# A change to a kernel

A Trainium2 kernel in raw Bass. Each change is traced through the code before it is run; then its result is given, and at the end why.

## The inputs

From the reference program:

~~~python
D_MODEL = 1024
BATCH = 1
SEQ = 1024
DEPTH = 1
CHUNK = 64
Q_BLOCK = 128
SGU_CHUNK = 128
HEAD_DIM = 64
D_ATTN = D_MODEL // 2
N_ATTN_HEADS = D_ATTN // HEAD_DIM
D_SGU = D_MODEL // 2
SGU_GROUP_DIM = 64
N_SGU_GROUPS = D_SGU // SGU_GROUP_DIM
D_MIX = D_ATTN + D_SGU
D_IN = 3 * D_ATTN + N_ATTN_HEADS + 2 * D_SGU
D_FF = -(-8 * D_MODEL // (3 * 256)) * 256
EPS = 1e-6
CTX_LEN = 256
GRID_W = 64
N_HEADS = 16
N_KV_HEADS = 4
GROUP = N_HEADS // N_KV_HEADS
HEAD_DIM_2 = D_MODEL // N_HEADS
ATTN_WIDTH = N_HEADS * HEAD_DIM_2
KV_WIDTH = N_KV_HEADS * HEAD_DIM_2
WINDOW = 128
ROPE_BASE = 10000.0
CONV_WIDTH = D_MODEL
CONV_SIZE = 3
N_EXPERTS = 16
EXPERT_FF = D_MODEL
CAPACITY_FACTOR = 2
N_MOD = 6
IN_WIDTH = ATTN_WIDTH + 2 * KV_WIDTH + 3 * CONV_WIDTH + 2 * D_MODEL
NEG_INF = -1e30
_drawn_inputs = setup_inputs
def setup_inputs(seed=0):
    out = dict(first_inputs(seed))
    for name, value in second_inputs(seed + 1).items():
        if name != "x":
            out[name + "_2"] = value
    return out
def setup_inputs(seed=0):
    import zlib
    import numpy as np
    out = dict(_drawn_inputs(seed))
    spreads = {}
    factors = {'sgu_ln_g': 4.874,
     'sgu_ln_b': 8.0,
     'ctx_2': 20.699,
     'b_mod_2': 3.038,
     'norm1_g_2': 7.39,
     'attn_sink_2': 8.0,
     'norm2_g_2': 51.621,
     'final_norm_g_2': 7.518,
     'c_ctx_2': 5.181,
     'w_proj_attn_2': 3.121}
    for name, (base, spread) in spreads.items():
        noise = np.random.default_rng([zlib.crc32(name.encode()), seed]).standard_normal(out[name].shape)
        drawn = base * np.exp(spread * noise) if base else spread * noise
        out[name] = jnp.asarray(drawn.astype(out[name].dtype))
    for name, factor in factors.items():
        out[name] = (out[name] * factor).astype(out[name].dtype)
    return out
~~~

## The kernel

This version passes the check below. Parts that the changes do not touch are left out, as marked.

~~~python
from contextlib import ExitStack
import numpy as np
import concourse.bass as bass
from concourse import mybir
F32 = mybir.dt.float32
F32R = mybir.dt.float32r
U32 = mybir.dt.uint32
ALU = mybir.AluOpType
ACT = mybir.ActivationFunctionType
AX = mybir.AxisListType
KB = 256
EPS = 1e-6
NEG = -1.0e30
NT = 8
SLAB = 204.25
AR0 = 48
SHARED = {
# ... lines 18 to 30 left out
    "low": "x_low at_low zu_low xn2_low h_low o2_low y_low m2_low hb_low xe_low md_low tn_low",
    "s_acc": "s1_acc s2_acc", "s_max": "s1_max s2_max", "s_exp": "s1_exp s2_exp",
    "p_turned": "p1_turned p2_turned", "p_out_a": "p1_out_a p2_out_a", "p_out_v": "p1_out_v p2_out_v",
# ... lines 34 to 41 stand in the diff
    "load0": "x_in0 h_in0 q_in0", "load10": "cs_in ws_in wd_in2 k_in", "mod0": "mod_raw0 wd_in3 y_back0", "mod1": "mod_raw1 wd_in4 y_back1", "ln_dma": "ln_in wd_in5 grow_in",
    "xast0": "xa_st0 dn_add_T0 rope_st0", "xast1": "xa_st1 dn_add_Tb rope_st1", "xast2": "xa_st2 dn_add_Tc rope_st2",
    "xhst0": "xh_st0 dn_add_S0 x2n_st0", "xhst1": "xh_st1 dn_add_Sb x2n_st1", "xhst2": "xh_st2 dn_add_Sc",
# ... lines 45 to 51 left out
        self.new_sem, self.sems, self.count, self.value = new_sem, {}, {}, {}
# ... lines 53 to 60 left out
        self.count = {}
class Unsent:
    def then_inc(self, sem, by):
        return self
class Engine:
    def __init__(self, name, e, marks):
        self.name, self.e, self.marks, self.seen = name, e, marks, {}
        self.turn, self.freed, self.kept = 0, [None] * 8, ()
    def did(self, name, *key):
        return self._counted(name, key, 1)
# ... lines 71 to 76 left out
        m.count[SEM_OF.get(name, name)] = m.counted(name) + by
        m.value[(name, *key)] = m.value[(name,)] = m.counted(name)
        return m.sem(name), by
    def wait_ge(self, name, *key):
        m = self.marks
        if self.e is None:
            return
        value = m.value[(name, *key)] if key or name[-1] != "~" else m.counted(name)
        sem = m.sem(name)
        if self.seen.get(sem.name, 0) < value:
            self.e.wait_ge(sem, value)
            self.seen[sem.name] = value
    def bank(self, *freed_by):
        while self.turn % 8 in self.kept:
            self.turn += 1
        b = self.turn % 8
        self.turn += 1
        self.take(b, *freed_by)
        return b
# ... lines 96 to 99 left out
    def matmul(self, o, l, r, first, last, **k):
        return Unsent() if self.e is None else self.e.matmul(o, l, r, start=first, stop=last, **k)
    def transpose(self, o, i, ident):
        return Unsent() if self.e is None else self.e.transpose(o, i, ident)
    def activation(self, o, i, fn, **k):
        return Unsent() if self.e is None else self.e.activation(o, i, fn, **k)
    def tensor_tensor(self, o, a, b, op):
# ... lines 107 to 114 stand in the diff
        return Unsent() if self.e is None else self.e.tensor_tensor_scan(*a)
    def tensor_copy(self, o, i):
        return Unsent() if self.e is None else self.e.tensor_copy(o, i)
    def tensor_reduce(self, *a):
        return Unsent() if self.e is None else self.e.tensor_reduce(*a)
    def reciprocal(self, o, i):
# ... lines 121 to 126 stand in the diff
        return Unsent() if self.e is None else self.e.bn_stats(o, i)
# ... lines 128 to 131 left out
    def max(self, o, i):
        return Unsent() if self.e is None else self.e.max(o, i)
    def max_index(self, o, v, i):
        return Unsent() if self.e is None else self.e.max_index(o, v, i)
    def match_replace(self, o, v, i, with_):
        return Unsent() if self.e is None else self.e.match_replace(o, v, i, with_)
# ... lines 138 to 140 left out
        return Unsent() if self.e is None else self.e.dma_start(o, i, accum_op=ALU.add)
    def indirect_dma_start(self, *a, **k):
        return Unsent() if self.e is None else self.e.indirect_dma_start(*a, **k)
# ... lines 144 to 151 left out
def wrows(w, c0, n, k0=0, nk=8):
    return w[k0 * 128:(k0 + nk) * 128, c0:c0 + n].rearrange("(k p) n -> p k n", p=128)
def tile128(i):
    return slice(i * 128, (i + 1) * 128)
def half512(h):
    return slice(h * 512, (h + 1) * 512)
# ... lines 158 to 163 left out
):
    ctx = ExitStack()
    with ctx:
        def sb(name, shape, dt=F32):
            return ctx.enter_context(nc.sbuf_tensor(name, shape, dt))
        def new_sem(name):
            return ctx.enter_context(nc.semaphore(name))
        x1_dram, x2_dram, xh_dram, xa_dram, y_dram, sa_dram, sc_dram = (
# ... lines 172 to 179 left out
        base = -(-nc.sbuf_base // 32) * 32
        sb("M", [128, int(SLAB * KB)])
        pieces = {}
        def piece(kb, n, dt):
            at_ = (int(kb * KB), n, dt)
            if at_ not in pieces:
                assert at_[0] + n <= SLAB * KB, (kb, n)
                pieces[at_] = nc.alloc_sbuf_tensor_at(f"m{len(pieces)}", [128, n], dt, offset=base + 4 * at_[0])
            return pieces[at_][:]
# ... lines 189 to 202 stand in the diff
        def rr(kb, *dims):
            return shaped(piece(AR0 + kb, int(np.prod(dims)), F32R), dims)
# ... lines 205 to 209 left out
        WT = []
        def whole(v):
            return v
        def feat(w, c0, n=256, gain=None):
            WT.append(([(whole, wrows(w, c0, n))], 8, n, gain))
        def rows4(w, c0, k0, nk=4, gain=None):
            WT.append(([(whole, wrows(w, c0, 512, k0, nk))], nk, 512, None if gain is None else gain + k0))
        def pair(wa, ca, cb_, gain=None):
# ... lines 218 to 226 left out
        for c0 in (128, 256, 384):
# ... lines 228 to 230 left out
        for c0 in (2056, 1544):
# ... lines 232 to 234 left out
        for c0 in (0, 512):
# ... lines 236 to 275 left out
        def w_raw(n):
            _, nk, cols_, _ = WT[n]
            return piece(8 * (n % 2), 2048, F32)[:, 0:nk * cols_].rearrange("p (k n) -> p k n", n=cols_)
        def w_split(n):
            _, nk, cols_, _ = WT[n]
# ... lines 281 to 283 left out
        def w_load(sp, n):
            parts, nk, cols_, _ = WT[n]
# ... lines 286 to 289 left out
        def w_high(act, n, k0=0, k1=8):
            if n >= W_END:
                return
            _, nk, cols_, gain = WT[n]
# ... lines 294 to 306 left out
        def w_low(dve, n, k0=0, k1=8):
            if n >= W_END:
                return
            _, nk, cols_, gain = WT[n]
# ... lines 311 to 324 left out
        bank_of = {}
# ... lines 326 to 338 left out
        def tok_group(pe, n, i, k0, nk, K, lhs, sem, key, freed_by, wk0=0):
# ... lines 340 to 347 left out
        def ps(sem, *key):
            return PS[:, bank_of.get((sem, *key), 0), :]
# ... lines 350 to 355 left out
        def turned(sem, *key, m=4):
            return ps(sem, *key)[:, 0:m * 128].rearrange("p (k n) -> p k n", n=128)
        ssq, ssum, rs8 = sm(8, 2), sm(8), sm(8)
        one, bfc = sm(1), sm(1)
# ... lines 360 to 380 left out
        X = ar(112, 8, 1024)
# ... lines 382 to 594 left out
            dve.tensor_scalar(fa[0:8], fz[0:8], -1.0, None, ALU.mult).then_inc(*dve.did("gate", "neg"))
            dve.wait_ge("gate", "neg")
            dve.tensor_tensor(fa[0:8], fa[0:8], fz[0:8], ALU.min).then_inc(*dve.did("gate", "min"))
            w_low(dve, W_V)
            dve.wait_ge("act_in", "gate_ln")
            dve.scalar_tensor_tensor(ctmp[0:8], fz[0:8], 0.0, fa[0:8], ALU.min, ALU.subtract).then_inc(*dve.did("gate", "log"))
# ... lines 601 to 605 left out
            dve.tensor_scalar(c8[0:8], cTk[0:8], -8.0, None, ALU.mult).then_inc(*dve.did("gate", "c8"))
# ... lines 607 to 1370 left out
        W_RING = [(P, t, b) for P, b in (("P1", "B11"), ("P2", "B21"), ("P7", "B22")) for t in range(11)]
# ... lines 1372 to 2862 left out
        def mix_masks(pool):
# ... lines 2864 to 2867 left out
            pool.affine_select(out=amask[:, 256:384], in_=amask[:, 256:384], compare_op=ALU.is_ge, fill=NEG, base=0,
                               pattern=[[1, 128]], channel_multiplier=-1).then_inc(*pool.did("amask", 0))
            pool.affine_select(out=amask[:, 512:640], in_=amask[:, 512:640], compare_op=ALU.is_ge, fill=NEG, base=0,
                               pattern=[[-1, 128]], channel_multiplier=1).then_inc(*pool.did("amask", 1))
            pool.affine_select(out=amask0[:, 384:512], in_=amask0[:, 384:512], compare_op=ALU.is_ge, fill=NEG, base=0,
                               pattern=[[-1, 128]], channel_multiplier=1).then_inc(*pool.did("amask", 2))
# ... lines 2874 to 2993 left out
        xt3 = [ar(136 + 4 * j, 1024) for j in range(3)]
# ... lines 2995 to 3001 stand in the diff
        pause = sm(1)
        idx_first, idx_half = sm(1), sm(2)
        gates, idxT, sel, diff = sm(16), sm(16), sm(16), sm(16)
        tab = sm(1)
        ROUTE = [("out", 0, 0, 0, 4), ("out", 1, 0, 0, 4), ("out", 2, 0, 0, 4), ("out", 0, 0, 4, 8), ("out", 1, 0, 4, 8),
# ... lines 3007 to 3023 stand in the diff
            return m2h[:, k, tile128(i)], m2l[:, k, tile128(i)]
# ... lines 3025 to 3041 left out
        def out2_part(pe, i, c, k0, k1):
# ... lines 3043 to 3050 left out
            if k1 == 8:
# ... lines 3052 to 3057 stand in the diff
            for a in range(2):
                t = pe.transpose(PS[:, b, 8 * a:8 * a + 8], a2raw[0:8, a, :], ident[0:8, 0:8])
            t.then_inc(*pe.did("a2_turned"))
            for what, *part in ROUTE:
# ... lines 3062 to 3076 left out
                elif what == "route":
# ... lines 3078 to 3083 left out
                        pe.wait_ge(*x3T_out(i, 4))
                    for k in range(k0, k1):
# ... lines 3086 to 3096 stand in the diff
            w_high(act, W_O2 + 1)
            w_high(act, W_O2 + 2)
            w_high(act, W_O2 + 3)
            for what, *part in ROUTE:
                i, *part = part or (0,)
                if what == "out" and part[2] == 8:
                    c = part[0]
                    act.wait_ge("x3_half~", i, c)
                    square(act, x3b[i % 4][:, half512(c)], q3[:, i, c:c + 1], "x3", i, c, junk=junk)
                elif what == "norm":
                    act.wait_ge("mean", "x3", i)
                    act.activation(s3[:, i:i + 1], s3[:, i:i + 1], ACT.Sqrt).then_inc(*act.did("root", "x3", i))
                    if i == 7:
                        act.wait_ge("masks", "one")
                        act.activation(tab, one, ACT.Exp).then_inc(*act.did("act_table"))
                elif what == "turn" and part[0] == 4:
                    act.wait_ge("x3_turned", i, 4)
                    if i >= 2:
                        act.wait_ge("lg_acc", i - 2)
                    act.activation(x3T[i % 2][:, 4:8, :], turned("x3_turned", i, 4), ACT.Copy).then_inc(*act.did("x3T_out_a", i, 4))
                elif what == "choose":
                    act.wait_ge("lg_shifted", i)
                    act.activation(aff_of(i), aff_of(i), ACT.Exp, accum_out=e3[:, i:i + 1]).then_inc(*act.did("lg_exp", i))
# ... lines 3120 to 3125 stand in the diff
        def out2_dve(dve):
# ... lines 3127 to 3130 left out
            dve.wait_ge("a2_turned")
            dve.tensor_copy(a2cols, ps("a2_turned")[:, 0:16].rearrange("p (a k) -> p a k", k=8)).then_inc(*dve.did("a2_cols"))
# ... lines 3133 to 3137 left out
            for what, *part in ROUTE:
# ... lines 3139 to 3163 left out
                    dve.tensor_tensor(xt3[i % 3], xt3[i % 3], sh2row, ALU.add).then_inc(*dve.did("hx2", i))
                elif what == "shift":
                    dve.wait_ge("lc_acc")
                    dve.tensor_copy(lc, ps("lc_acc")[:, 0:16]).then_inc(*dve.did("lc_out"))
# ... lines 3168 to 3171 left out
                    dve.tensor_copy(x3T[i % 2][:, 0:4, :], turned("x3_turned", i, 0)).then_inc(*dve.did("x3T_out_v", i, 0))
                elif what == "choose":
                    p, l, e = ps("lg_acc", i)[:, 0:16], l3[:, i:i + 1], e3[:, i:i + 1]
                    dve.wait_ge("lg_acc", i)
                    dve.wait_ge("rstd", "x3", i)
                    dve.wait_ge("lc_out")
                    dve.scalar_tensor_tensor(aff_of(i), p, r3[:, i:i + 1], lc, ALU.mult, ALU.add).then_inc(*dve.did("lg_raw", i))
                    dve.wait_ge("lg_raw", i)
                    dve.tensor_reduce(l, aff_of(i), AX.X, ALU.max).then_inc(*dve.did("dve_order~"))
                    dve.wait_ge("dve_order~")
                    dve.tensor_scalar(aff_of(i), aff_of(i), l, None, ALU.subtract).then_inc(*dve.did("lg_shifted", i))
                    dve.wait_ge("lg_exp", i)
# ... lines 3184 to 3189 stand in the diff
            pool.memset(jrev, 0.0).then_inc(*pool.did("pool_order~"))
# ... lines 3191 to 3199 stand in the diff
                    pool.wait_ge("grows_in")
                    pool.tensor_tensor(v, v, A2row, ALU.mult).then_inc(*pool.did("pool_order~"))
                    pool.wait_ge("pool_order~")
                    pool.tensor_tensor(v, v, sh2row, ALU.add).then_inc(*pool.did("hx2_last"))
                    pool.wait_ge("hx2_last")
                else:
                    pool.wait_ge("hx2", i)
                pool.dma_start(xh_dram[tile128(i), :], xt3[i % 3]).then_inc(*pool.landed(f"xh_st{i % 3}", i))
# ... lines 3208 to 3214 stand in the diff
            for what, j in steps:
                if what in ("turn_x", "turn_h"):
# ... lines 3217 to 3220 left out
        NR = 11
        e_places = [0, 8] + [AR0 + 8 * j for j in range(6)] + [AR0 + 140, AR0 + 104, AR0 + 128]
        e_names = ["w_raw0", "w_raw1"] + [f"e_raw{j}" for j in range(2, NR)]
        e_split_places = [32, 16, AR0 + 48, AR0 + 88]
        def e_raw(n):
            return piece(e_places[n % NR], 2048, F32).rearrange("p (k n) -> p k n", n=1024)
# ... lines 3227 to 3234 stand in the diff
            if n < 2:
# ... lines 3236 to 3238 left out
            elif n == 8:
                for s_ in range(3):
                    sp.wait_ge(f"xh_st{s_}")
                sp.wait_ge("x3_turned", 7, 4)
            elif n == 10:
                sp.wait_ge("x3_scaled")
# ... lines 3245 to 3258 stand in the diff
            act.activation(e_split(n)[0], e_raw(n), ACT.Copy).then_inc(*act.did("e_high", n))
        def e_low(dve, n):
            if n >= 188:
                return
            H, L = e_split(n)
            dve.wait_ge("e_high", n)
            dve.tensor_tensor(L, e_raw(n), H.bitcast(F32), ALU.subtract).then_inc(*dve.did("e_low", n))
        def e_low_early(pool, n):
            H, L = e_split(n)
            pool.wait_ge("e_high", n)
            pool.tensor_tensor(L, e_raw(n), H.bitcast(F32), ALU.subtract).then_inc(*pool.did("e_low_p", n))
# ... lines 3270 to 3272 left out
        def keep_busy(pe, n):
            b = pe.bank()
# ... lines 3275 to 3282 stand in the diff
            pe.transpose(PS[:, b, 0:32], vals[0:32], ident[0:32, 0:32])
# ... lines 3284 to 3298 stand in the diff
            return left[(r_ - 1) % 3][0:32] if r_ else ps("aff_turned")[0:32, :]
# ... lines 3300 to 3323 stand in the diff
            a_val, a_idx, b_val, b_idx = vT[:, 0:16], vT[:, 32:48], p[:, 16:32], p[:, 48:64]
            dve.scalar_tensor_tensor(diff, a_idx, -512.0, b_idx, ALU.add, ALU.subtract).then_inc(*dve.did("chosen"))
            dve.tensor_tensor(sel, a_val, b_val, ALU.is_ge).then_inc(*dve.did("chosen"))
            dve.tensor_tensor(gates, a_val, b_val, ALU.max).then_inc(*dve.did("chosen", "gates"))
# ... lines 3328 to 3344 stand in the diff
            for n in range(8, 192):
# ... lines 3346 to 3352 left out
        def expert_product(pe, n, lhs, what, e, freed_by):
            banks = [pe.bank(freed_by, e, c) for c in range(3 if (what, e) == ("down", 15) else 2)]
# ... lines 3355 to 3357 left out
            for kg, c in order:
                if (what, e) == ("down", 15):
                    last_product(pe, n + kg, banks[c], kg, c)
                    if (kg, c) == (0, 2):
# ... lines 3362 to 3368 stand in the diff
                pe.wait_ge(*e_low_of(n + kg))
# ... lines 3370 to 3372 left out
                if kg == 3:
                    t.then_inc(*pe.did("e_out", what, e, c))
                elif c == 1:
# ... lines 3376 to 3382 stand in the diff
            for k in range(2):
                w = e_raw(n)[:, k, LAST_PART[c]]
                t = pe.matmul(PS[:, b, 0:512 if c == 0 else 256], hb_turned[:, 2 * kg + k, :], w, kg + k == 0, kg + k == 4)
            if kg == 3:
                t.then_inc(*pe.did("e_out", "down", 15, c))
# ... lines 3388 to 3391 left out
        def e_freed(n):
            return w_freed.get(n, ("e_acc", n))
        def moe_pe(pe):
            turn_x_pe(pe, 0)
            for what, e, n in moe_order:
                if what == "gate":
                    if e:
# ... lines 3399 to 3414 stand in the diff
                    expert_product(pe, n, (hbh, hbl), "down", e, "ey_out")
        def turn_x_pe(pe, e):
            for k0 in (0, 4):
# ... lines 3418 to 3423 stand in the diff
                    act.wait_ge("e_out", "up", e - 1, 1)
                act.activation(xeh[:, k0:k0 + 4, :], turned("xe_turned", e, k0), ACT.Copy).then_inc(*act.did("xe_high", e, k0))
        def turn_x_dve(dve, e):
            for k0 in (0, 4):
                dve.wait_ge("xe_high", e, k0)
                dve.tensor_tensor(xel[:, k0:k0 + 4, :], turned("xe_turned", e, k0), xeh[:, k0:k0 + 4, :].bitcast(F32),
                                  ALU.subtract).then_inc(*dve.did("xe_low", e, k0))
        def moe_act(act):
            turn_x_act(act, 0)
            for what, e, n in moe_order:
# ... lines 3434 to 3455 left out
                elif (what, e) == ("down", 15):
                    root_of(act, ssum[:, 2:4], "f", 1)
# ... lines 3458 to 3474 stand in the diff
                        hb_round(act, e, k0)
        def hb_round(act, e, k0):
            act.wait_ge("hb_turned", e, k0)
            if e:
# ... lines 3479 to 3485 stand in the diff
                    e_low(dve, n + 4)
                    hidden(dve, 14, 0)
# ... lines 3488 to 3497 left out
                elif (what, e) == ("up", 15):
# ... lines 3499 to 3501 left out
                    hidden(dve, 15, 0)
                    final_scale(dve, 0, (1,))
# ... lines 3504 to 3526 stand in the diff
                        dve.wait_ge(f"xa_st{s_}")
                    for c in range(2):
# ... lines 3529 to 3535 stand in the diff
            dve.wait_ge("eg_out", e, c)
            if e:
                dve.wait_ge("hb_turned", e - 1, 4)
            dve.tensor_tensor(hb[:, half512(c)], ps("e_acc", "up", e, c), sil[c], ALU.mult).then_inc(*dve.did("eu_out", e, c))
        def hb_rest(dve, e, k0):
            dve.wait_ge("hb_high", e, k0)
            dve.tensor_tensor(hbl[:, k0:k0 + 4, :], turned("hb_turned", e, k0), hbh[:, k0:k0 + 4, :].bitcast(F32),
                              ALU.subtract).then_inc(*dve.did("hb_low", e, k0))
        def gather(pool, e):
            if e:
                pool.wait_ge("xe_turned", e - 1, 4)
            pool.indirect_dma_start(xg, None, xh_dram,
                                    bass.IndirectOffsetOnAxis(ap=idxT[:, e:e + 1].bitcast(U32), axis=0)).then_inc(
                *pool.landed("xg_in", e))
        def moe_pool(pool):
# ... lines 3551 to 3554 left out
            for c, sem in ((0, ("xg_half",)), (1, ("xg_in", 0))):
                pool.wait_ge("idx_half", c)
# ... lines 3557 to 3562 stand in the diff
                if what == "turn_x" and e < 15:
                    gather(pool, e + 1)
                elif what == "down" and e < 15:
# ... lines 3566 to 3572 stand in the diff
        XF = [ar(kb, 1024) for kb in (24, 28, 32, 36, 40, 44, 140, 144)]
# ... lines 3574 to 3608 left out
            dve.scalar_tensor_tensor(yt[:, cs], ps("e_acc", "down", 15, c)[:, 0:512 if c == 0 else 256], gates[:, 15:16],
                                     g2row[:, cs], ALU.mult, ALU.mult).then_inc(*dve.did("ey_out", 15, c))
# ... lines 3611 to 3757 left out
    row = (n // 64).astype(np.float32)[:, None] * inv[None, :]
# ... lines 3759 to 3782 left out
~~~

## The check

Each version is built for the chip and then run in the instruction-level simulator with its race detector on. The run must end, and the outputs must be finite and agree with the reference within bounds. A version can fail by a data race, a semaphore race, a deadlock, NaN or inf, wrong values, a read of memory that it has not written, or a refusal by the build. The simulator fills memory that was never written with NaN and refuses most reads of bytes that still belong to an earlier tile.

## Change 1, to the kernel above

~~~diff
--- before.py
+++ after.py
@@ -34,8 +34,9 @@
     "o_acc": "o1_acc o2_acc", "o_out": "o1_out o2_out",
     "out_a": "q1_out_a v1_out_a v2_out_a dn_s1 dn_neg st_s1 st_c11 g_out",
     "out_v": "q1_out_v v1_out_v v2_out_v f_out tn_diff_v",
-    "pe_route": "a2_turned lg_acc lc_acc x3_turned aff_turned", "act_route": "lg_exp act_table x3T_out_a x3_scaled",
-    "dve_route": "hx2 x3T_out_v x3_gated x3_half~",
+    "pe_route": "a2_turned lg_acc lc_acc x3_turned aff_turned row_turned rank_out",
+    "act_route": "lg_exp act_table x3T_out_a x3_scaled rank_value xe_raw",
+    "dve_route": "hx2 x3T_out_v x3_gated x3_half~ rank_column rank_slots",
     "load1": "x_in1 e_raw2 h_in1 q_in1", "load2": "x_in2 e_raw3 h_in2 q_in2", "load3": "x_in3 e_raw4 h_in3 q_in3", "load4": "x_in4 e_raw5 h_in4 q_in4",
     "load5": "x_in5 e_raw6 h_in5 q_in5", "load6": "x_in6 e_raw7 h_in6 q_in6", "load7": "x_in7 e_raw8 h_in7 q_in7",
     "load8": "cb_in0 e_raw9 wd_in0 xr_in0", "load9": "cb_in1 e_raw10 wd_in1 xr_in1",
@@ -107,8 +108,8 @@
         return Unsent() if self.e is None else self.e.tensor_tensor(o, a, b, op)
     def tensor_scalar(self, o, a, s1, s2, op0, *op1):
         return Unsent() if self.e is None else self.e.tensor_scalar(o, a, s1, s2, op0, *op1)
-    def scalar_tensor_tensor(self, o, a, s, b, op0, op1):
-        return Unsent() if self.e is None else self.e.scalar_tensor_tensor(out=o, in0=a, scalar=s, in1=b, op0=op0, op1=op1)
+    def scalar_tensor_tensor(self, o, a, s, b, op0, op1, **k):
+        return Unsent() if self.e is None else self.e.scalar_tensor_tensor(out=o, in0=a, scalar=s, in1=b, op0=op0, op1=op1, **k)
     def tensor_tensor_reduce(self, **k):
         return Unsent() if self.e is None else self.e.tensor_tensor_reduce(**k)
     def tensor_tensor_scan(self, *a):
@@ -121,6 +122,8 @@
         return Unsent() if self.e is None else self.e.reciprocal(o, i)
     def memset(self, o, v):
         return Unsent() if self.e is None else self.e.memset(o, v)
+    def iota(self, o, **k):
+        return Unsent() if self.e is None else self.e.iota(o, allow_small_or_imprecise_dtypes=True, **k)
     def affine_select(self, **k):
         return Unsent() if self.e is None else self.e.affine_select(**k)
     def bn_stats(self, o, i):
@@ -189,14 +192,15 @@
         ident = sb("ident", [128, 128])[:]
         vecT = sb("vecT", [128, 64])[:]
         bsT = sb("bsT", [128, 8])[:]
-        small = sb("small", [128, 448])
+        tri = sb("tri", [128, 128])[:]
+        small = sb("small", [128, 512])
         PS = ctx.enter_context(nc.psum_tensor("PS", [128, 8, 512], F32))
         taken = [0]
         def sm(*dims):
             n = int(np.prod(dims))
             v = small[:, taken[0]:taken[0] + n]
             taken[0] += n
-            assert taken[0] <= 448, taken
+            assert taken[0] <= 512, taken
             return shaped(v, dims)
         def ar(kb, *dims):
             return shaped(piece(AR0 + kb, int(np.prod(dims)), F32), dims)
@@ -2995,7 +2999,7 @@
         x3T = [ar(68 + 4 * j, 8, 128) for j in range(2)]
         wr, aff2, wr2, affT, jrev = ar(148, 8, 16), ar(148.5, 4, 32), ar(149, 8, 16), ar(149.5, 512), ar(151.5, 128)
         a2cols, lc, sh2b, a2raw = sm(2, 8), sm(16), ar(144, 8, 128), sil[0][:, 0:256].rearrange("p (a n) -> p a n", n=128)
-        vals, idx, idf, vT = ar(68, 128), ar(68.5, 128), ar(69, 128), ar(69.5, 64)
+        vals, idx, idf, vT = ar(148, 128), ar(149, 128), ar(148.5, 128), ar(136, 64)
         gated, junk = sil
         q3, s3, r3 = ssq, ssum, rs8
         l3, e3 = sm(8), sm(8)
@@ -3007,17 +3011,61 @@
                  ("out", 2, 0, 4, 8), ("shift",), ("out", 0, 1, 0, 8), ("norm", 0),
                  ("out", 1, 1, 0, 8), ("turn", 0, 0), ("turn", 0, 4), ("norm", 1),
                  ("out", 2, 1, 0, 8), ("route", 0, 0, 8), ("turn", 1, 0), ("turn", 1, 4), ("norm", 2), ("choose", 0),
-                 ("out", 3, 0, 0, 8), ("route", 1, 0, 8), ("turn", 2, 0), ("turn", 2, 4), ("choose", 1),
-                 ("out", 3, 1, 0, 8), ("route", 2, 0, 8), ("norm", 3), ("choose", 2),
-                 ("out", 4, 0, 0, 8), ("turn", 3, 0), ("turn", 3, 4),
+                 ("out", 3, 0, 0, 8), ("row", 0), ("route", 1, 0, 8), ("turn", 2, 0), ("turn", 2, 4), ("choose", 1),
+                 ("out", 3, 1, 0, 8), ("row", 1), ("route", 2, 0, 8), ("norm", 3), ("choose", 2),
+                 ("out", 4, 0, 0, 8), ("row", 2), ("turn", 3, 0), ("turn", 3, 4),
                  ("out", 4, 1, 0, 8), ("route", 3, 0, 8), ("norm", 4), ("choose", 3),
-                 ("out", 5, 0, 0, 8), ("turn", 4, 0), ("turn", 4, 4),
+                 ("out", 5, 0, 0, 8), ("row", 3), ("turn", 4, 0), ("turn", 4, 4),
                  ("out", 5, 1, 0, 8), ("route", 4, 0, 8), ("norm", 5), ("choose", 4),
-                 ("out", 6, 0, 0, 8), ("turn", 5, 0), ("turn", 5, 4), ("pair", 0),
-                 ("out", 6, 1, 0, 8), ("route", 5, 0, 8), ("norm", 6), ("choose", 5),
-                 ("out", 7, 0, 0, 8), ("turn", 6, 0), ("turn", 6, 4), ("pair", 1),
-                 ("out", 7, 1, 0, 4), ("route", 6, 0, 8), ("turn", 7, 0), ("choose", 6), ("out", 7, 1, 4, 8),
-                 ("pair", 2), ("route", 7, 0, 4), ("turn", 7, 4), ("norm", 7), ("route", 7, 4, 8), ("choose", 7), ("pair", 3)]
+                 ("out", 6, 0, 0, 8), ("row", 4), ("turn", 5, 0), ("turn", 5, 4), ("pair", 0), ("own", 0), ("own", 1),
+                 ("out", 6, 1, 0, 8), ("route", 5, 0, 8), ("norm", 6), ("choose", 5), ("own", 2),
+                 ("out", 7, 0, 0, 8), ("row", 5), ("turn", 6, 0), ("turn", 6, 4), ("pair", 1), ("own", 3), ("own", 4),
+                 ("out", 7, 1, 0, 4), ("route", 6, 0, 8), ("turn", 7, 0), ("rank", 5), ("choose", 6), ("out", 7, 1, 4, 8),
+                 ("row", 6), ("pair", 2), ("route", 7, 0, 4), ("turn", 7, 4), ("norm", 7), ("rank", 6), ("route", 7, 4, 8),
+                 ("choose", 7), ("row", 7), ("pair", 3), ("rank", 7)]
+        R_BANK, FIRST_RANKED = 0, 5
+        ranked = PS[:, R_BANK:R_BANK + 2, :].rearrange("p a n -> p (a n)")
+        column = ar(148, 128)
+        compared = piece(AR0 + 149.5, 1024, mybir.dt.bfloat16)
+        slot_no, one_hot = ar(70, 128), ar(120, 8, 128)
+        token = sm(8, 2)
+        n_ge, n_eq, n_gt, rank = sm(8), sm(8), sm(8), sm(8)
+        idx0, gate0 = sm(1), sm(1)
+        def first_column(i):
+            return aff_of(i)[:, 0:1]
+        def count(dve, i, c0, c1, other, op, out_):
+            dve.wait_ge("dve_order~")
+            dve.scalar_tensor_tensor(compared[:, 0:c1 - c0], ranked[:, c0:c1], first_column(i), other, op, ALU.mult,
+                                     accum_out=out_[:, i:i + 1]).then_inc(*dve.did("dve_order~"))
+        def rank_own(dve, i):
+            n = 128 * (i + 1)
+            count(dve, i, 0, n, one.to_broadcast([128, n]), ALU.is_ge, n_ge)
+            count(dve, i, n - 128, n, tri, ALU.is_equal, n_eq)
+        def rank_first(dve, i):
+            dve.wait_ge("row_turned", FIRST_RANKED - 1)
+            dve.wait_ge("masks", "tri")
+            rank_own(dve, i)
+            n, end = 128 * (i + 1), 128 * FIRST_RANKED
+            if n < end:
+                count(dve, i, n, end, one.to_broadcast([128, end - n]), ALU.is_gt, n_gt)
+            else:
+                dve.wait_ge("dve_order~")
+                dve.tensor_tensor(rank[:, 0:i + 1], n_ge[:, 0:i + 1], n_eq[:, 0:i + 1], ALU.subtract).then_inc(*dve.did("dve_order~"))
+                dve.wait_ge("dve_order~")
+                dve.tensor_tensor(rank[:, 0:i], rank[:, 0:i], n_gt[:, 0:i], ALU.add).then_inc(*dve.did("dve_order~"))
+        def rank_next(dve, i):
+            dve.wait_ge("row_turned", i)
+            dve.wait_ge("rank_value", i - 1)
+            dve.wait_ge("dve_order~")
+            over = compared[:, 0:128 * i].rearrange("p (j n) -> p j n", n=128)
+            dve.tensor_tensor(over, ranked[:, tile128(i)].unsqueeze(1).to_broadcast([128, i, 128]),
+                              token[:, 0:i, 1].unsqueeze(2).to_broadcast([128, i, 128]), ALU.is_gt).then_inc(*dve.did("dve_order~"))
+            dve.wait_ge("dve_order~")
+            dve.tensor_reduce(n_gt[:, 0:i], over, AX.X, ALU.add).then_inc(*dve.did("dve_order~"))
+            rank_own(dve, i)
+            dve.tensor_tensor(rank[:, 0:i], rank[:, 0:i], n_gt[:, 0:i], ALU.add).then_inc(*dve.did("dve_order~"))
+            dve.wait_ge("dve_order~")
+            dve.tensor_tensor(rank[:, i:i + 1], n_ge[:, i:i + 1], n_eq[:, i:i + 1], ALU.subtract).then_inc(*dve.did("dve_order~"))
         def aff_of(i):
             return aff2[:, i % 4, 16 * (i // 4):16 * (i // 4) + 16]
         def m2lhs(k, i):
@@ -3052,6 +3100,9 @@
                 t.then_inc(*pe.did("o2p_acc", i, c))
         def out2_pe(pe):
             pe.turn = 0
+            for _ in range(2):
+                pe.bank("rank_slots")
+            pe.kept = (R_BANK, R_BANK + 1)
             b = pe.bank("a2_cols")
             bank_of["a2_turned",] = b
             pe.wait_ge("grows_in")
@@ -3086,11 +3137,14 @@
                         t = pe.matmul(ps("lg_acc", i)[:, 0:16], x3T[i % 2][:, k, :], wr2[:, k, :], k == 0, k == 7)
                     if k1 == 8:
                         t.then_inc(*pe.did("lg_acc", i))
+                elif what == "row":
+                    pe.wait_ge("rank_column", i)
+                    pe.transpose(PS[:, R_BANK + i // 4, tile128(i % 4)], column, ident).then_inc(*pe.did("row_turned", i))
                 elif what == "pair":
                     if i == 0:
                         b = pe.bank("top_found", 0)
                         bank_of["aff_turned",] = b
-                        pe.kept = (b,)
+                        pe.kept += (b,)
                     pe.wait_ge("softmax", i + 4)
                     pe.transpose(PS[0:32, bank_of["aff_turned",], tile128(i)], aff2[:, i, :], ident).then_inc(*pe.did("aff_turned", i))
         def out2_act(act):
@@ -3120,6 +3174,9 @@
                     if i == 6:
                         act.wait_ge("masks", "one")
                         act.activation(tab, one, ACT.Sqrt).then_inc(*act.did("act_table"))
+                elif what == "row":
+                    act.wait_ge("softmax", i)
+                    act.activation(token[:, i, 1:2], first_column(i), ACT.Copy).then_inc(*act.did("rank_value", i))
             act.wait_ge("rstd", "x3", 7)
             act.wait_ge(f"xh_st{7 % 3}", 4)
             act.activation(xt3[7 % 3], x3b[7 % 4], ACT.Copy, scale=r3[:, 7:8]).then_inc(*act.did("x3_scaled"))
@@ -3184,6 +3241,14 @@
                     dve.reciprocal(e, e).then_inc(*dve.did("dve_order~"))
                     dve.wait_ge("dve_order~")
                     dve.tensor_scalar(aff_of(i), aff_of(i), e, None, ALU.mult).then_inc(*dve.did("softmax", i))
+                    dve.wait_ge("softmax", i)
+                    if i:
+                        dve.wait_ge("row_turned", i - 1)
+                    dve.tensor_copy(column, first_column(i).to_broadcast([128, 128])).then_inc(*dve.did("rank_column", i))
+                elif what == "own":
+                    rank_first(dve, i)
+                elif what == "rank":
+                    rank_next(dve, i)
         def out2_pool(pool):
             pool.wait_ge("p_acc", 15)
             pool.dma_start(wr, w_router_2[0].rearrange("(k p) n -> p k n", p=128)).then_inc(*pool.landed("wr_in"))
@@ -3191,9 +3256,17 @@
             pool.wait_ge("pool_order~")
             pool.affine_select(out=jrev, in_=jrev, compare_op=ALU.not_equal, fill=1.0, base=-127,
                                pattern=[[1, 128]], channel_multiplier=1).then_inc(*pool.did("masks", "jrev"))
+            pool.memset(tri, 1.0).then_inc(*pool.did("pool_order~"))
+            pool.wait_ge("pool_order~")
+            pool.affine_select(out=tri, in_=tri, compare_op=ALU.is_ge, fill=0.0, base=0,
+                               pattern=[[1, 128]], channel_multiplier=-1).then_inc(*pool.did("masks", "tri"))
+            pool.iota(token[:, :, 0], pattern=[[128, 8]], base=0, channel_multiplier=1).then_inc(*pool.did("masks", "token"))
             for i in range(NT):
                 pool.wait_ge("x3_half~", i, 1)
                 pool.dma_start(xa_dram[tile128(i), :], x3b[i % 4]).then_inc(*pool.landed(f"xa_st{i % 4}", i))
+                if i == 6:
+                    pool.wait_ge("lg_acc", 6)
+                    pool.iota(slot_no, pattern=[[1, 128]], base=0, channel_multiplier=0).then_inc(*pool.did("masks", "slot"))
                 if i == 7:
                     v = xt3[7 % 3]
                     pool.wait_ge("x3_scaled")
@@ -3208,7 +3281,11 @@
         EW, moe_order = [], []
         for e_ in range(16):
             steps = [("gate", e_), ("up", e_), ("turn_x", e_ + 1), ("down", e_ - 1), ("turn_h", e_)]
-            if e_ == 14:
+            if e_ == 0:
+                steps = [("gate", 0), ("up", 0), ("turn_h", 0), ("down", 0), ("turn_x", 1)]
+            elif e_ == 1:
+                steps = [("gate", 1), ("up", 1), ("turn_x", 2), ("turn_h", 1)]
+            elif e_ == 14:
                 steps = [("gate", 14), ("down", 13), ("up", 14), ("down", 14)]
             elif e_ == 15:
                 steps = [("gate", 15), ("up", 15), ("down", 15)]
@@ -3227,8 +3304,9 @@
         def e_split(n):
             s = piece(e_split_places[n % 4], 4096, F32R)
             return tuple(s[:, o:o + 2048].rearrange("p (k n) -> p k n", n=1024) for o in (0, 2048))
+        EARLY = range(4, 11)
         def e_low_of(n):
-            return ("e_low_p" if n < 4 else "e_low", n)
+            return ("e_low_p" if n in EARLY else "e_low", n)
         def e_load(sp, n):
             if n >= 192:
                 return
@@ -3245,14 +3323,14 @@
                 for s_ in range(4):
                     sp.wait_ge(f"xa_st{s_}")
             elif n > 10:
-                sp.wait_ge(*e_low_of(n - NR))
+                sp.wait_ge(*(e_freed(n - NR) if n - NR < 4 else e_low_of(n - NR)))
             w, e, kg = EW[n]
             sp.dma_start(e_raw(n), wrows(w[0, e], 0, 1024, 2 * kg, 2)).then_inc(*sp.landed(e_names[n % NR], "e", n))
         def e_high(act, n):
             if n >= 188:
                 return
             act.wait_ge(e_names[n % NR], "e", n)
-            if n < 4:
+            if n < 8:
                 act.wait_ge("o2p_acc", 7, 1)
             else:
                 act.wait_ge(*e_freed(n - 4))
@@ -3275,8 +3353,19 @@
             for _ in range(n):
                 pe.matmul(PS[:, b, 0:128], ident, ident, True, True)
         def router_pe(pe):
-            pe.wait_ge("top", 11)
-            keep_busy(pe, 20)
+            keep_busy(pe, 14)
+            b = pe.bank("idx_half", "taken")
+            bank_of["rank_out",] = b
+            pe.wait_ge("masks", "token")
+            pe.wait_ge("rank_value", 7)
+            pe.wait_ge("rank_slots")
+            for i in range(NT):
+                t = pe.matmul(PS[:, b, 0:2], one_hot[:, i, :], token[:, i, :], i == 0, i == NT - 1)
+            t.then_inc(*pe.did("rank_out"))
+            pe.kept = (bank_of["aff_turned",],)
+            keep_busy(pe, 18)
+        def top_pe(pe):
+            pe.kept = ()
             b = pe.bank("top_taken")
             bank_of["top_turned",] = b
             pe.wait_ge("top_idf")
@@ -3284,15 +3373,13 @@
             pe.transpose(PS[:, b, 32:64], idf[0:32], ident[0:32, 0:32]).then_inc(*pe.did("top_turned"))
             b = pe.bank("idx_out")
             bank_of["top_reversed",] = b
-            pe.kept = ()
             pe.wait_ge("top_taken")
             pe.wait_ge("masks", "jrev")
             pe.matmul(PS[:, b, 0:64], jrev, vT, True, True).then_inc(*pe.did("top_reversed"))
-            keep_busy(pe, 24)
         def router_act(act):
-            for n in range(4):
+            for n in range(4, 8):
                 e_high(act, n)
-        left = (affT, ar(72, 512), ar(74, 512))
+        left = (affT, ar(136, 512), ar(138, 512))
         def top8(rows, r_):
             return rows[0:32, 8 * r_:8 * r_ + 8]
         def top_src(r_):
@@ -3300,24 +3387,50 @@
         def find8(dve, r_):
             dve.wait_ge("top_max", r_)
             dve.max_index(top8(idx, r_).bitcast(U32), top8(vals, r_), top_src(r_)).then_inc(*dve.did("top_found", r_))
+        def top_round(dve, r_):
+            if r_:
+                dve.wait_ge("top", r_ - 1)
+            dve.max(top8(vals, r_), top_src(r_)).then_inc(*dve.did("top_max", r_))
+            if r_:
+                find8(dve, r_ - 1)
+            if r_ < 15:
+                dve.wait_ge("top_max", r_)
+                if r_ > 2:
+                    dve.wait_ge("top_found", r_ - 3)
+                dve.match_replace(left[r_ % 3][0:32], top8(vals, r_), top_src(r_), -1.0).then_inc(*dve.did("top", r_))
+        def first_list(dve):
+            dve.wait_ge("masks", "slot")
+            dve.wait_ge("xa_st0", 4)
+            dve.wait_ge("x3_turned", 4, 4)
+            dve.wait_ge("dve_order~")
+            dve.tensor_tensor(one_hot, slot_no.unsqueeze(1).to_broadcast([128, 8, 128]),
+                              rank.unsqueeze(2).to_broadcast([128, 8, 128]), ALU.is_equal).then_inc(*dve.did("rank_slots"))
+            dve.wait_ge("aff_turned", 3)
+            dve.wait_ge("xh_st0", 6)
+            top_round(dve, 0)
+            dve.wait_ge("rank_out")
+            found, value = ps("rank_out")[:, 0:1], ps("rank_out")[:, 1:2]
+            for c in range(2):
+                dve.tensor_scalar(idx_half[:, c:c + 1].bitcast(U32), found, 2.0, float(c), ALU.mult, ALU.add).then_inc(
+                    *dve.did("idx_half", c))
+            dve.tensor_copy(idx0.bitcast(U32), found).then_inc(*dve.did("idx_half", "all"))
+            dve.tensor_copy(gate0, value).then_inc(*dve.did("idx_half", "taken"))
         def router_dve(dve):
-            dve.wait_ge("aff_turned", 3)
-            for r_ in range(16):
-                if r_:
-                    dve.wait_ge("top", r_ - 1)
-                dve.max(top8(vals, r_), top_src(r_)).then_inc(*dve.did("top_max", r_))
-                if r_:
-                    find8(dve, r_ - 1)
-                if r_ < 15:
-                    dve.wait_ge("top_max", r_)
-                    if r_ > 2:
-                        dve.wait_ge("top_found", r_ - 3)
-                    dve.match_replace(left[r_ % 3][0:32], top8(vals, r_), top_src(r_), -1.0).then_inc(*dve.did("top", r_))
+            first_list(dve)
+            for r_ in range(1, 5):
+                top_round(dve, r_)
+            turn_x_dve(dve, 0)
+            for r_ in range(5, 16):
+                top_round(dve, r_)
+            hidden(dve, 0, 0)
+            hidden(dve, 0, 1)
             find8(dve, 15)
             dve.wait_ge("top_found", 15)
             dve.tensor_copy(idf[0:32], idx[0:32].bitcast(U32)).then_inc(*dve.did("top_idf"))
             dve.wait_ge("top_turned")
             dve.tensor_copy(vT, ps("top_turned")[:, 0:64]).then_inc(*dve.did("top_taken"))
+            hb_rest(dve, 0, 0)
+            hb_rest(dve, 0, 4)
             dve.wait_ge("top_reversed")
             dve.wait_ge("top_taken")
             p = ps("top_reversed")
@@ -3328,17 +3441,12 @@
             dve.wait_ge("chosen", "gates")
             dve.tensor_tensor(diff, diff, sel, ALU.mult).then_inc(*dve.did("chosen", "diff"))
             dve.wait_ge("chosen", "diff")
-            dve.scalar_tensor_tensor(idx_first, b_idx[:, 0:1], 512.0, diff[:, 0:1], ALU.add, ALU.add).then_inc(*dve.did("dve_order~"))
-            dve.wait_ge("dve_order~")
-            for c in range(2):
-                dve.tensor_scalar(idx_half[:, c:c + 1].bitcast(U32), idx_first, 2.0, float(c), ALU.mult, ALU.add).then_inc(
-                    *dve.did("idx_half", c))
             dve.scalar_tensor_tensor(idxT.bitcast(U32), b_idx, 512.0, diff, ALU.add, ALU.add).then_inc(*dve.did("idx_out"))
         def router_pool(pool):
-            for n in range(4):
-                e_low_early(pool, n)
+            pass
         xg = ar(64, 1024)
         xeh, xel = rr(72, 8, 128), rr(76, 8, 128)
+        xef = ar(124, 8, 128)
         hb, hbh, hbl = ar(68, 1024), rr(112, 8, 128), rr(116, 8, 128)
         yt = ar(120, 1024)
         def moe_sp(sp):
@@ -3362,7 +3470,8 @@
                         turn_h_pe(pe, 15, 4)
                     continue
                 if (what, e) == ("gate", 0):
-                    pe.wait_ge("xe_low", 0, kg // 2 * 4)
+                    first_product(pe, n + kg, banks[c], kg, c)
+                    continue
                 if (what, e) == ("down", 14):
                     pe.wait_ge("hb_low", e, kg // 2 * 4)
                 H, L = e_split(n + kg)
@@ -3376,7 +3485,18 @@
                     t.then_inc(*pe.did("e_acc", n + kg))
                 if (what, e, kg, c) == ("up", 15, 2, 1):
                     turn_h_pe(pe, 15, 0)
+                if (what, e, kg, c) == ("down", 0, 2, 1):
+                    turn_x_pe(pe, 1)
             w_freed[n + 3] = ("e_out", what, e, 1)
+        def first_product(pe, n, b, kg, c):
+            pe.wait_ge(e_names[n % NR], "e", n)
+            pe.wait_ge("xe_raw", kg // 2 * 4)
+            for k in range(2):
+                t = pe.matmul(PS[:, b, :], xef[:, 2 * kg + k, :], e_raw(n)[:, k, half512(c)], kg + k == 0, kg + k == 4)
+            if kg == 3:
+                t.then_inc(*pe.did("e_out", "gate", 0, c))
+            elif c == 1:
+                t.then_inc(*pe.did("e_acc", n))
         def last_product(pe, n, b, kg, c):
             pe.wait_ge(e_names[n % NR], "e", n)
             pe.wait_ge("hb_high", 15, kg // 2 * 4)
@@ -3399,16 +3519,20 @@
                         pe.wait_ge("xe_low", e, 4)
                     expert_product(pe, n, (xeh, xel), "gate", e, "eg_out")
                 elif what == "up":
+                    if e == 0:
+                        pe.wait_ge("xe_low", 0, 4)
                     expert_product(pe, n, (xeh, xel), "up", e, "eu_out")
                     if e == 14:
                         turn_h_pe(pe, 14, 0)
                         turn_x_pe(pe, 15)
                         turn_h_pe(pe, 14, 4)
-                elif what == "turn_x" and e < 16:
+                elif what == "turn_x" and 1 < e < 16:
                     turn_x_pe(pe, e)
                 elif what == "turn_h":
                     for k0 in (0, 4):
                         turn_h_pe(pe, e, k0)
+                    if e == 0:
+                        top_pe(pe)
                 elif what == "down":
                     if e < 14:
                         pe.wait_ge("hb_low", e, 4)
@@ -3418,6 +3542,13 @@
                 pe.wait_ge(*(("xg_half",) if e == 0 and k0 == 0 else ("xg_in", e)))
                 turn4(pe, xg, k0, 4, "xe_turned", (e, k0), ("xe_low", e, k0))
         def turn_x_act(act, e):
+            if e == 0:
+                act.wait_ge("xa_st1", 5)
+                act.wait_ge("x3_turned", 5, 4)
+                act.wait_ge("hx2", 5)
+                for k0 in (0, 4):
+                    act.wait_ge("xe_turned", 0, k0)
+                    act.activation(xef[:, k0:k0 + 4, :], turned("xe_turned", 0, k0), ACT.Copy).then_inc(*act.did("xe_raw", k0))
             for k0 in (0, 4):
                 act.wait_ge("xe_turned", e, k0)
                 if e:
@@ -3458,17 +3589,24 @@
                     final_square(act, 4)
                     hb_round(act, 15, 4)
                     final_square(act, 5)
-                elif n is not None:
+                elif (what, e) == ("up", 0):
+                    for n_ in (8, 9, 10):
+                        e_high(act, n_)
+                elif (what, e) == ("down", 0):
+                    for n_ in (11, 12, 13):
+                        e_high(act, n_)
+                    turn_x_act(act, 1)
+                    e_high(act, 14)
+                elif n is not None and (what, e) != ("gate", 0):
                     for n_ in range(n, n + 4):
-                        if n_:
-                            e_high(act, n_ + 3)
+                        e_high(act, n_ + 3)
                 if what == "gate":
                     for c in range(2):
                         act.wait_ge("e_out", "gate", e, c)
                         if e:
                             act.wait_ge("eu_out", e - 1, c)
                         act.activation(sil[c], ps("e_acc", "gate", e, c), ACT.Silu).then_inc(*act.did("eg_out", e, c))
-                elif what == "turn_x" and e < 16:
+                elif what == "turn_x" and 1 < e < 16:
                     turn_x_act(act, e)
                 elif what == "turn_h":
                     for k0 in (0, 4):
@@ -3479,7 +3617,6 @@
                 act.wait_ge("e_out", "down", e - 1, 1)
             act.activation((hb_turned if e == 15 else hbh)[:, k0:k0 + 4, :], turned("hb_turned", e, k0), ACT.Copy).then_inc(*act.did("hb_high", e, k0))
         def moe_dve(dve):
-            turn_x_dve(dve, 0)
             for what, e, n in moe_order:
                 if (what, e) == ("up", 14):
                     e_low(dve, n + 3)
@@ -3504,23 +3641,28 @@
                     hidden(dve, 15, 1)
                     final_mean(dve, 1)
                     final_scale(dve, 1)
-                elif n is not None:
+                elif (what, e) == ("down", 0):
+                    for n_ in (11, 12, 13):
+                        e_low(dve, n_)
+                    turn_x_dve(dve, 1)
+                    e_low(dve, 14)
+                elif n is not None and n >= 12:
                     if (what, e) == ("gate", 15):
                         dve.wait_ge("sc_made")
                     for n_ in range(n, n + 4):
-                        if n_ and n_ not in (7, 8):
+                        if n_ not in (19, 20):
                             e_low(dve, n_ + 3)
-                if what == "up" and e < 14:
+                if what == "up" and 0 < e < 14:
                     for c in range(2):
                         hidden(dve, e, c)
-                elif what == "turn_x" and e < 16:
+                elif what == "turn_x" and 1 < e < 16:
                     turn_x_dve(dve, e)
-                elif what == "turn_h":
+                elif what == "turn_h" and e:
                     for k0 in (0, 4):
                         hb_rest(dve, e, k0)
-                    if e == 0:
-                        e_low(dve, 10)
-                        e_low(dve, 11)
+                    if e == 1:
+                        e_low(dve, 22)
+                        e_low(dve, 23)
                 elif what == "down" and e < 15:
                     dve.wait_ge("grows_in")
                     for s_ in range(4):
@@ -3529,7 +3671,7 @@
                         dve.wait_ge("e_out", "down", e, c)
                         if e:
                             dve.wait_ge("sc_st", e - 1)
-                        dve.scalar_tensor_tensor(yt[:, half512(c)], ps("e_acc", "down", e, c), gates[:, e:e + 1],
+                        dve.scalar_tensor_tensor(yt[:, half512(c)], ps("e_acc", "down", e, c), gate0 if e == 0 else gates[:, e:e + 1],
                                                  g2row[:, half512(c)], ALU.mult, ALU.mult).then_inc(*dve.did("ey_out", e, c))
         def hidden(dve, e, c):
             dve.wait_ge("e_out", "up", e, c)
@@ -3557,6 +3699,8 @@
                 pool.indirect_dma_start(xg[:, half512(c)], None, xh_dram.rearrange("r (a n) -> (r a) n", n=512),
                                         bass.IndirectOffsetOnAxis(ap=idx_half[:, c:c + 1].bitcast(U32), axis=0)).then_inc(
                     *pool.landed(*sem))
+            for n in EARLY:
+                e_low_early(pool, n)
             pool.wait_ge("idx_out")
             gather(pool, 1)
             for what, e, n in moe_order:
@@ -3566,7 +3710,7 @@
                     pool.wait_ge("ey_out", e, 1)
                     if e:
                         pool.wait_ge("sc_st", e - 1)
-                    pool.indirect_dma_start(xa_dram, bass.IndirectOffsetOnAxis(ap=idxT[:, e:e + 1].bitcast(U32), axis=0),
+                    pool.indirect_dma_start(xa_dram, bass.IndirectOffsetOnAxis(ap=(idxT[:, e:e + 1] if e else idx0).bitcast(U32), axis=0),
                                             yt, None, compute_op=ALU.add).then_inc(*pool.landed("sc_st", e))
                     if e == 14:
                         pool.memset(pause, 0.0).then_inc(*pool.did("sc_made"))
~~~

### Trace

1. Inventory in diff order.
- Sems: PE, ACT and DVE groups gain `row_turned`, `rank_out`, `rank_value`, `xe_raw`, `rank_column`, `rank_slots`.
- Wrappers: `scalar_tensor_tensor` takes keywords; `iota` is new.
- Space: `tri` [128,128]; `small` grows from 448 to 512.
- `vals`, `idx`, `idf`, `vT` move to 148, 149, 148.5, 136.
- `ROUTE` gains `row`, `own`, `rank`. Added: `ranked` (banks 0 and 1), `column`, `compared`, `slot_no`, `one_hot`, `token`, counters.
- `out2_pe` keeps banks 0 and 1. ACT, DVE and Pool gain ranking work.
- `moe_order` is new for experts 0 and 1. `EARLY` is 4..10.
- `e_load` and `e_high` waits change. The router is split, and `left` moves to 136 and 138.
- `xef` at 124, `first_product`, `gate0`, `idx0`, and the expert 0 and 1 placement of splits and turns.

2. Space. `M` is 209,152 bytes per partition, `ident` 512, `vecT` 256, `bsT` 32, `tri` 512, `small` 2048. The total is 212,512 against about 212,800, leaving about 300. Other allocations are left out. New `sm` use is 16+32+2 = 50 words, and 64 were added. `compared` starts at word 50,560 and even its word-count assertion reaches 51,584, below 52,288. It fills 149.5 to 151.5 and stops at `jrev`.

3. Does `column` destroy the router weights? `wr` is at 148. The copy follows `dve.wait_ge("lc_out")` and the logits, so the shift product is past. Later copies wait `row_turned, i - 1`. `vals` reuses it only after `rank_next(7)` waited row 7. `idx` covers `wr2`, whose last reader, `lg_acc` 7, was awaited. `idf` covers `aff2`; `aff_turned` 3 and the path through `rank_out` (PE waits `rank_value` 7) close its readers.

4. Is the rank right? `tri` is 1 for f >= p. `n_ge` counts columns 0 to the end of the own tile; `n_eq` removes equals at f >= p, including self. Later tiles add only strict greaters. For tile 4 the end is 640, so the `else` branch forms ranks 0..4 and adds `n_gt` for 0..3. `rank_next(5)` adds `n_gt` to ranks 0..4. This gives distinct ranks with the lower token first on ties. The counts are sums of 0 and 1 in an fp32 output.

5. DVE reads of its own results: every `count` waits `dve_order~`, the reduce waits for `over`, and the last subtract waits for `n_eq`. `rank += n_gt` just after `rank_own` reads only values covered by the waits inside it. The Trainium skill says the DRAIN does not secure a Vector read-after-write, and here waits do.

6. Buffers under `slot_no` and `one_hot`. `slot_no` (70) lies in `x3T[0]`, last used by tile 6; Pool waits `lg_acc` 6. That product needs no later Pool work. `one_hot` (120) waits `xa_st0` 4 and `x3_turned` 4; `xef` (124) waits the tile 5 store, turn and `hx2`. `left[1]` and `left[2]` lie in `xt3[0]`, whose last store is tile 6, and `xh_st0` 6 is awaited. The definition of `x3b` is left out.

7. Row writes and rank reads share banks 0 and 1. PE writes `PS[:, R_BANK + i // 4, tile128(i % 4)]`: rows 0..3 in bank 0, rows 4..7 in bank 1. `rank_first` waits only `row_turned` 4.
- `own` 0 and `own` 1 come after row 4 and before `choose` 5. Row 5 needs `rank_column` 5, made in `choose` 5, whose `dve_order~` waits cover both. No overlap.
- `own` 2 comes after `choose` 5. DVE has already incremented `rank_column` 5. Its counts read 0:384, 256:384, then n = 384 to end = 640, so the third reads 384:512 in bank 0 and 512:640 in bank 1.
- PE runs `("out", 7, 0, 0, 8)` and then `("row", 5)`, which waits `rank_column` 5 and writes bank 1, columns 128:256.

8. Does anything put row 5 after `own` 2? `row` prints only the one wait, already met before `own` 2 starts. PE's preceding `out` 7 half 0 takes a bank freed by an earlier evacuation; a wait on `own` 2 has no printed source, since its counts increment only `dve_order~`. In the other direction, `own` 2 waits row 4, not row 5. Nothing printed orders the two. The columns are disjoint, but the Trainium skill's PSUM page states that TensorE writing and VectorE reading one bank and quadrant at once raise a collision even at disjoint columns. All four quadrants are used by both.

9. The others. `own` 3 and `own` 4 follow DVE's turn 6 copy, which waits `x3_turned` 6, issued on PE after row 5; matmuls complete in order, so row 5 is over. Row 6 needs `choose` 6, after `rank` 5; its `dve_order~` waits cover `own` 3 and 4 too. Row 7 needs `choose` 7, after `rank` 6. Only the pair `own` 2 and row 5 is open.

10. Deadlock over routing. `rank` 5 needs row 5 and `rank_value` 4; `rank` 6 needs row 6 and `rank_value` 5; each source stands earlier in `ROUTE`. Five banks remain after `pair` 0; route 6 reuses a bank whose old value is consumed ahead on DVE.

11. Expert order. Gate 0 takes weights 0..3 raw, up 0 takes 4..7, down 0 takes 8..11, gate 1 takes 12..15, up 1 takes 16..19. Lows 4..10 come from Pool, 11..14 from DVE at down 0. From n = 12 DVE makes 15..21, `turn_h` 1 makes 22 and 23, and gate 2 goes on from 24, its index 20 being skipped. Every low has one maker. Load 11 waits `e_acc` 0, load 14 gate 0's end, load 15 `e_low_p` 4.

12. Turn 1 inside down 0: PE turns after group 2. ACT has by then only needed `e_acc` 8 and 9 for highs 12 and 13, and `e_high` 14 follows the turn. Gather 1 waits `idx_out`, reached through `top_pe`, which precedes down 0. No cycle appears. `gate0` and `idx0` replace column 0 of `gates` and `idxT` for expert 0.

13. Weighing. Values, reuse and the split schedule hold on the printed lines. The one unclosed place is a PSUM bank conflict between row 5's transpose and the third count of `own` 2. It depends on bank-level rather than byte-level checking, and on the lack of an order rather than a certain overlap. The forecast is a data race of the bank kind, with a pass close behind.

Verdict before the run: it fails with a data race (chance of passing: 49 in 100).

### Result

The version failed with a data race.

~~~text
PsumBankConflict: PSUM bank conflict (core 0): DVE READ(PS) and the earlier PE WRITE(PS) both use PSUM bank 1, partitions 0-31, and nothing orders them: the earlier instruction is PE instruction #10083 and engine DVE is only synchronized with PE instructions through #10058.
Prior Instruction I-23560 :  PE Matmult wait:S[s_dve_route]>=47 out=[dt.float32@PS_set+640:[[4096, 128], [1, 128]]] in=[dt.float32@ident_set:[[128, 128], [1, 128]], dt.float32@m166_215_set:[[128, 128], [1, 128]]] start_tensor_calc=True stop_tensor_calc=True is_transpose=True tile_size=(128, 128) tile_position=(0, 0)  update:S[s_pe_route]++1
Current Instruction I-10985 : DVE TensorScalarPtr wait:S[s_dve_order]>=65 out=[dt.bfloat16@m172_221_set:[[1024, 128], [1, 256]], dt.float32@small_set+447:[[512, 128], [1, 1]]] in=[dt.float32@PS_set+384:[[4096, 128], [1, 256]], dt.float32@m167_216_set+64:[[128, 128], [1, 1]], dt.float32@small_set+32:[[512, 128], [0, 256]]] op0=AluOpType.is_gt reverse0=False op1=AluOpType.mult reverse1=False apply_transpose=False is_tensor_scalar_addr=False is_scalar_tensor_tensor=True is_tensor_tensor_scan=False negate_second_output=False  update:S[s_dve_order]++1
~~~

## Trying a fix

Steps 7 and 8 already found it. PE instruction #10083, `out=PS_set+640`, is row 5's transpose in bank 1; the DVE `is_gt` count over `PS_set+384`, 256 columns, is `own` 2's third, scalar `m167_216_set+64`. DVE knows PE only through #10058. `("own", 2)` after `("choose", 5)` leaves both unordered.

~~~diff
--- before.py
+++ after.py
@@ -3019,5 +3019,5 @@
                  ("out", 5, 1, 0, 8), ("route", 4, 0, 8), ("norm", 5), ("choose", 4),
                  ("out", 6, 0, 0, 8), ("row", 4), ("turn", 5, 0), ("turn", 5, 4), ("pair", 0), ("own", 0), ("own", 1),
-                 ("out", 6, 1, 0, 8), ("route", 5, 0, 8), ("norm", 6), ("choose", 5), ("own", 2),
+                 ("out", 6, 1, 0, 8), ("route", 5, 0, 8), ("norm", 6), ("own", 2), ("choose", 5),
                  ("out", 7, 0, 0, 8), ("row", 5), ("turn", 6, 0), ("turn", 6, 4), ("pair", 1), ("own", 3), ("own", 4),
                  ("out", 7, 1, 0, 4), ("route", 6, 0, 8), ("turn", 7, 0), ("rank", 5), ("choose", 6), ("out", 7, 1, 4, 8),
~~~

With `own` 2 first, the `dve_order~` waits inside `choose` 5 cover its three counts before `rank_column` 5 is raised, and row 5 waits for that. `own` 2 itself needs only row 4, already awaited, so no cycle arises. No buffer or total changes. `own` 3 and 4 stay behind turn 6, and rows 6 and 7 behind their ranks. The remaining risk is a second fault in the router or expert schedule that this stop hid. Chance of passing: 77 in 100.

The patched version passed the check.

The pass confirms that `own` 2 ahead of `choose` 5 orders its counts before row 5; the patched version was not run on a chip. The fault is cured by position, without a new wait. The forecast's "`own` 2 itself needs only row 4" is inexact: `rank_first` also waits `masks`, `tri`, which `own` 0 had already awaited.

## Why change 1 failed

The deciding rule is on the Trainium skill's PSUM page: two engines on one bank and quadrant at the same time collide, whatever the columns. A chip would be harmed when the two overlap in time: the run ends with error 1004, and the read mostly returns wrong data, which can give wrong ranks.

Before the change these lines had no such pair. PE turned the routing values into the `aff_turned` bank alone, and DVE read it after `aff_turned` 3, the last of those transposes.

The trace in hindsight. Steps 7 and 8 decided it, and their column ranges and banks recount correctly.

One small false word in step 7: `rank_first` "waits only `row_turned` 4". It also has `dve.wait_ge("masks", "tri")`, a Pool signal that does not order PE here.

Step 9 rests on a left-out wait before DVE's turn 6 copy. Step 10's bank reuse, step 8's bank evacuation and step 6's `x3b` placement also rest on left-out lines.

The first result settles step 13's doubt about bank-level checking, but that run stopped before it could test steps 10 to 12. The patched version moves one entry of `ROUTE` and leaves the lines of steps 11 and 12 as they were, so its pass bears those steps out as far as the check reaches.

To carry over. When an access to PSUM is added, split its column range into 512-word fp32 banks. For each access by another engine to the same bank and quadrant, look for a completion wait that puts one of the two first, even where the columns are disjoint. An order in either direction is enough.
